# A change to a kernel

A Trainium2 kernel in raw Bass. Each change is traced through the code before it is run; then its result is given, and at the end why.

## The inputs

From the reference program:

~~~python
D_MODEL = 1024
BATCH = 1
SEQ = 256
DEPTH = 2
GRID_W = 64
CTX_LEN = 256
HEAD_DIM = 64
ATTN_HEADS = 8
KV_HEADS = 2
Q_PER_KV = ATTN_HEADS // KV_HEADS
ATTN_WIDTH = ATTN_HEADS * HEAD_DIM
KV_WIDTH = KV_HEADS * HEAD_DIM
WINDOW = 128
BLOCK = 128
FOURIER_GROUPS = 4
FOURIER_GROUP_DIM = 64
FOURIER_WIDTH = FOURIER_GROUPS * FOURIER_GROUP_DIM
CONV_GROUPS = 4
CONV_WIDTH = 256
CONV_TAPS = 3
MIX_WIDTH = ATTN_WIDTH + FOURIER_WIDTH + CONV_WIDTH
PROJ_SIZES = (ATTN_WIDTH, KV_WIDTH, KV_WIDTH, ATTN_WIDTH,
              FOURIER_WIDTH, FOURIER_WIDTH,
              CONV_WIDTH, CONV_WIDTH, CONV_WIDTH, CONV_WIDTH)
PROJ_WIDTH = 2 * ATTN_WIDTH + 2 * KV_WIDTH + 2 * FOURIER_WIDTH + 4 * CONV_WIDTH
ROPE_FREQS = HEAD_DIM // 4
ROPE_BASE = 10000.0
NORM_EPS = 1e-6
N_EVEN = (DEPTH + 1) // 2
N_ODD = DEPTH // 2
N_MOD = 9
D_FF = 2816
EPS = 1e-6
DA_HEADS = 4
DA_HD = 64
DA_VD = 2 * DA_HD
ML_HEADS = 4
ML_QK = 64
ML_V = 128
ML_CONV = 3
GLA_HEADS = 4
GLA_K = 128
CHUNK = 64
def setup_inputs(seed=0):
    out = dict(first_inputs(seed))
    for name, value in second_inputs(seed + 1).items():
        if name != "x":
            out[name + "_2"] = value
    return out
def setup_inputs(seed=0):
    import zlib
    import numpy as np
    out = dict(_drawn_inputs(seed))
    spreads = {}
    factors = {'b_mod': 3.092,
     'sink': 21.561,
     'conv_b': 8.0,
     'mlstm_conv_b_2': 3.831,
     'mlstm_norm_g_2': 3.322}
    for name, (base, spread) in spreads.items():
        noise = np.random.default_rng([zlib.crc32(name.encode()), seed]).standard_normal(out[name].shape)
        drawn = base * np.exp(spread * noise) if base else spread * noise
        out[name] = jnp.asarray(drawn.astype(out[name].dtype))
    for name, factor in factors.items():
        out[name] = (out[name] * factor).astype(out[name].dtype)
    return out
~~~

## The kernel

This version passes the check below. Parts that the changes do not touch are left out, as marked.

~~~python
import math
from contextlib import ExitStack
import numpy as np
import concourse.bass as bass
from concourse import mybir
F32 = mybir.dt.float32
U32 = mybir.dt.uint32
F32R = mybir.dt.float32r
ALU = mybir.AluOpType
ACT = mybir.ActivationFunctionType
AX = mybir.AxisListType
P = 128
D = 1024
KC = D // P
SEQ = 256
CTX = 256
NT = SEQ + CTX
TT = NT // P
DEPTH = 2
# ... lines 20 to 26 left out
FC = D_FF // P
# ... lines 28 to 32 left out
CHUNK = 64
# ... lines 34 to 36 left out
RING = 4
LEAD = 2
FH = FC // 2
SEG = 256
NEG = -1.0e30
def shape_constants():
# ... lines 43 to 49 left out
    for p in range(P):
        axis, half, f = (p % 64) // 32, (p % 32) // 16, p % 16
# ... lines 52 to 75 left out
    same = s // CHUNK == tq // CHUNK
# ... lines 77 to 96 left out
        self.kind, self.rises, self.kw, self.start = kind, rises, kw, {}
    def at(self, name, k=0):
        return self.start.get(name, 0) + k
def gemm_rises(n, per, evac, fed, sumsq):
    r = {"unit_done": n * per, "w_hi": n * per - (0 if fed else LEAD)}
    r["w_ready"] = r["w_hi"]
    for j in range(4):
        r[f"bank_free{j}"] = len(range(j // 2, n, 2)) if evac == "tok" else len(range(j, n, 4))
    if evac == "swiglu":
        r["g_hi_ready"] = r["g_ready"] = n // 2
    if sumsq:
        r["sq_ready"] = r["sq_used"] = n
        r["sums_clear"] = 1
    return r
def plan():
# ... lines 112 to 120 stand in the diff
    def norm(mode, nt, n=0, **kw):
        r = {"ms_sum": 1, "rms_ready": 1, "rstd_ready": 1}
        if mode == "pre":
            r.update({"t_ready": KC, "hi_ready": KC, "h_ready": KC})
        else:
            r["normed"] = KC * (nt // SEQ)
        add("norm", r, mode=mode, nt=nt, n=n, **kw)
    def feed(after=None):
        add("feed", {"w_hi": LEAD, "w_ready": LEAD}, after=after)
# ... lines 130 to 163 stand in the diff
    add("load", {"tokens_T": 8, **{f"bank_free{b}": 1 for b in range(8)}}, which=1)
# ... lines 165 to 179 stand in the diff
            gemm(w, 0, 8, "copy", dst=0)
            gemm(w, 1024, 2, "tok", dst=0)
            gemm(w, 1536, 4, "copy", dst=8)
            gemm(w, 2048, 2, "tok", dst=512)
            gemm(w, 2560, 4, "copy", dst=12, fed=False)
# ... lines 185 to 192 left out
            gemm(("even_w_out_2", 0), 0, 8, "resid", l=l, g=1, sumsq="resid")
        else:
            gemm(w, 0, 4, "copy", tok=(0, SEQ), dst=0)
            gemm(w, 512, 4, "copy", dst=4)
            gemm(w, 1024, 4, "tok", dst=0)
            gemm(w, 2048, 8, "copy", tok=(0, SEQ), dst=8, fed=False)
            add("odd", {"lr_done": 1, "lr_sb": 1, "z_done": 8, "z_sb": 8, "la_ln": 2, "cums": 8,
                        "c_exp": 8, "ckd": 8, "ckd_T": 8, "ckd_sb": 8, "st_done": 8, "st_sb": 8,
                        "x_exp": 8, "x_in": 8, "xkd_T": 8, "xkd_sb": 8, "a_done": 8, "a_sb": 8,
                        "u_done": 24, "u_sb": 24, "o_done": 1, "o_sb": 4, "r_silu": 1, "hsq": 4, "hsum": 4, "hms": 4, "hrms": 4,
# ... lines 203 to 209 stand in the diff
    for p in ph:
        p.start = dict(total)
        for k, v in p.rises.items():
            total[k] = total.get(k, 0) + v
    return ph, total
def build_program(nc, t, const, out):
    phases, total = plan()
    seen = {}
    with ExitStack() as stack:
        def sb(name, shape, dt=F32):
            return stack.enter_context(nc.sbuf_tensor(name, shape, dt))
        sizes = {"resid": KC * NT, "big": 24 * NT, "hT": KC * NT, "mixT": KC * NT, "vtok": TT * D, "stage": STAGE * KC * P,
                 "scr": 2 * RING * KC * P, "modw": 2 * KC * SEG}
# ... lines 223 to 227 left out
        sb("stretch", [P, sum(sizes.values())])
        def over(name, base, at, shape, dt=F32):
            return nc.alloc_sbuf_tensor_at(name, shape, dt, offset=base_of[base] + 4 * at)
        resid = over("resid", "resid", 0, [P, KC, NT])
        big = over("big", "big", 0, [P, 24 * NT])
        big3 = big[:, :].rearrange("p (c n) -> p c n", n=NT)
# ... lines 234 to 238 left out
        modw = over("modw", "modw", 0, [P, 2, KC, SEG])
        h_hi = over("h_hi", "hT", 0, [P, KC, NT], F32R)
        h_lo = over("h_lo", "mixT", 0, [P, KC, NT], F32R)
        g_hi = over("g_hi", "big", 0, [P, 12, NT], F32R)
        g_lo = over("g_lo", "big", 12 * NT, [P, 12, NT], F32R)
        w_hi = over("w_hi", "scr", 0, [P, RING, KC, P], F32R)
        w_lo = over("w_lo", "scr", 4096, [P, RING, KC, P], F32R)
        modb = sb("modb", [P, 2, SEG])
        modr = sb("modr", [P, 2, SEG])
# ... lines 248 to 252 left out
        svec = sb("svec", [P, 2, KC, 32])
        modT = [sb(f"modT{i}", [P, 24 if i < 2 else 72, 2]) for i in range(4)]
        modA = [sb(f"modA{i}", [P, 2 if i < 2 else 6, KC, 2]) for i in range(4)]
# ... lines 256 to 258 left out
        sg = work[:, 2560:3584].rearrange("p (s n) -> p s n", n=NT)
        gt = work[:, 3584:4096]
# ... lines 261 to 272 left out
        ps = stack.enter_context(nc.psum_tensor("ps", [P, 8, BANK], F32))
        sems = {}
        def S(name):
            if name not in sems:
                sems[name] = stack.enter_context(nc.semaphore(name))
            return sems[name]
        def up(ins, name, times=1, by=1):
            seen[name] = seen.get(name, 0) + times * by
            return ins.then_inc(S(name), by)
        def C(name):
            a, n = CONST_COLS[name]
            return cst[:, a:a + n]
        for n in list(total) + ["consts_in", "tokens_in", "zeroed", "eps_set", "dve_chain", "act_chain", "out_written"]:
            S(n)
        w_full = [S(f"w_full{s}") for s in range(STAGE)]
        mod_full = [S(f"mod_full{s}") for s in range(2)]
        ident = C("ident")
        ropeC, ropeS = C("rope")[:, 0:SEQ], C("rope")[:, SEQ:2 * SEQ]
        dftn = C("dftn").rearrange("p (t c n) -> p t c n", t=2, c=2)
        wmask = C("wmask").rearrange("p (t k) -> p t k", t=2)
        mmask = C("mmask").rearrange("p (d t k) -> p d t k", d=2, t=2)
        gmask = C("gmask").rearrange("p (d k) -> p d k", d=2)
        restart = C("restart").rearrange("p (d k) -> p d k", d=2)
        onesPP = ones[:, 0:P]
        xstage = vtok[:, :, :]
# ... lines 298 to 300 left out
        block = stack.enter_context(nc.Block())
        def weight(key):
            w = t[key[0]]
            for i in key[1:]:
                w = w[i]
            return w
        def evacuated(eng, p):
# ... lines 308 to 313 stand in the diff
                full -= 1
            if full > 1:
                with eng.Fori(0, full) as i:
                    yield i, range(step), full
            elif full == 1:
# ... lines 319 to 324 stand in the diff
                x = j * k["per"] + s + LEAD
                if rounds > 1 or k["fed"] or i * k["step"] * k["per"] + x < k["n"] * k["per"]:
                    yield x
        def sp_setup(eng, p):
            loads = 0
# ... lines 330 to 359 left out
                eng.dma_start(wgla[32 * d:32 * d + 16, :], t["gla_w_gate_2"][d]).then_inc(S("consts_in"), 16)
            loads += 2 + 8 + 4
            assert loads == CONST_LOADS
        CONST_LOADS = 33
        def sp_load(eng, p):
# ... lines 365 to 388 stand in the diff
                            eng.wait_ge(S("w_ready"), i * (step * per) + (u - STAGE + 1))
                        rows = slice(k["row0"], k["row0"] + KC)
                        if k["evac"] == "swiglu":
                            col = i * (2 * P) + (k["col0"] + (j // 2) * P + (j % 2) * D_FF)
                        elif k["evac"] == "tok":
                            col = i * (4 * P) + (k["col0"] + (2 * j + s) * P)
                        else:
                            col = i * (4 * P) + (k["col0"] + j * P)
                            first = k["row0"] + sum(ks[:s])
                            rows = slice(first, first + ks[s])
                        eng.dma_start(stage[:, u % STAGE, 0:rows.stop - rows.start, :], w3[:, rows, bass.ds(col, P)]).then_inc(w_full[u % STAGE], 16)
        def sp_store(eng, p):
            for tile in range(2):
                for half in range(2):
                    eng.wait_ge(S("out_sb"), 2 * tile + half + 1)
                    eng.dma_start(out[tile * P:(tile + 1) * P, half * 512:half * 512 + 512],
                                  vtok[:, tile, half * 512:half * 512 + 512]).then_inc(S("out_written"), 16)
            eng.wait_ge(S("out_written"), 64)
        mm, tr = nc.tensor.matmul, nc.tensor.transpose
        def pe_setup(eng, p):
            eng.wait_ge(S("consts_in"), 16 * CONST_LOADS)
            up(tr(ps[:, 0, 0:120], rows1[:, :], ident[0:120, 0:120]), "rows_T")
# ... lines 411 to 417 stand in the diff
                eng.wait_ge(S("normed"), p.at("normed"))
            evacuated(eng, p)
# ... lines 420 to 447 stand in the diff
            if p.at("rms_ready"):
                eng.wait_ge(S("rms_ready"), p.at("rms_ready"))
            up(mm(ps[:, 7, 0:nt], onesPP, sqsum[:, 0:nt], start=True, stop=True), "ms_sum")
        W_X = (("hi", "hi"), ("hi", "lo"), ("lo", "hi"))
        def pe_gemm(eng, p):
            k = p.kw
            a, b = k["tok"]
            ks, u0, per, step, evac = k["ks"], p.at("unit_done"), k["per"], k["step"], k["evac"]
# ... lines 456 to 490 stand in the diff
                for half in range(2):
                    for c in range(4):
                        last = tr(ps[:, 2 * tile + half, c * P:(c + 1) * P], hT[:, half * 4 + c, tile * P:(tile + 1) * P], ident)
                    up(last, "out_T")
# ... lines 495 to 500 left out
        def act_setup(eng, p):
# ... lines 502 to 504 left out
            for blk in range(2):
                up(act(svec[:, blk, :, 0:2], cols1[:, 16 * blk:16 * blk + 16].rearrange("p (v k) -> p k v", v=2), ACT.Silu), "s_ready")
        def act_load(eng, p):
            a = 0 if p.kw["which"] == 0 else SEQ
            for c in range(1, KC, 2):
                eng.wait_ge(S("tokens_T"), p.at("tokens_T", c + 1))
                up(act(resid[:, c, a:NT], ps[:, c, a:NT], ACT.Copy), f"bank_free{c}")
        def act_squares(eng, p):
# ... lines 513 to 515 left out
            if p.kw["after"] == "post" or p.at("normed"):
                eng.wait_ge(S("normed"), p.at("normed") - (KC * (nt // SEQ) if p.kw["after"] == "post" else 0))
            for c in range(KC):
                if p.kw["after"] == "load":
                    eng.wait_ge(S(f"bank_free{c}"), p.at(f"bank_free{c}"))
                else:
                    eng.wait_ge(S("normed"), p.at("normed") + (c + 1 - KC) * (nt // SEQ))
# ... lines 523 to 527 left out
        def act_norm(eng, p):
# ... lines 529 to 533 left out
            if mode == "pre":
                m = 2 * p.kw["block"] + p.kw["l"]
                for c in range(KC):
                    eng.wait_ge(S("t_ready"), p.at("t_ready", c + 1))
                    for v in range(nt // SEQ):
                        sh = modT[m][:, p.kw["n"] * 24 + c, v:v + 1]
                        cols = slice(v * SEQ, (v + 1) * SEQ)
                        last = act(h_hi[:, c, cols], tnorm[:, c % 3, cols], ACT.Identity, bias=sh, scale=1.0)
                    up(last, "hi_ready")
        def act_split(eng, u, i=0, turn=0, rounds=1):
            eng.wait_ge(w_full[u % STAGE], i * (16 * turn // STAGE) + (16 * (u // STAGE) + 16))
            if u >= RING:
                eng.wait_ge(S("unit_done"), i * turn + (u - RING + 1))
            up(act(w_hi[:, u % RING], stage[:, u % STAGE], ACT.Copy), "w_hi", rounds)
        def act_feed(eng, p):
            if p.kw["after"]:
                eng.wait_ge(S(p.kw["after"]), p.at(p.kw["after"]))
            for s in range(LEAD):
                act_split(eng, p.at("unit_done") + s)
# ... lines 553 to 555 left out
        def act_gemm(eng, p):
            k = p.kw
            a, b = k["tok"]
            n = b - a
            u0, per, step, evac = p.at("unit_done"), k["per"], k["step"], k["evac"]
            turn = per * step
            for i, js, rounds in turns(eng, k["n"], step, peel=not k["fed"]):
                for j in js:
                    for x in splits(p, i, j, rounds):
                        act_split(eng, u0 + x, i, turn, rounds)
                    if evac == "swiglu" and j % 2 == 0:
                        eng.wait_ge(S("unit_done"), i * turn + (u0 + j + 1))
                        eng.wait_ge(S(f"bank_free{j + 1}"), p.at(f"bank_free{j + 1}") + i)
                        up(act(sg[:, j // 2, 0:n], ps[:, j, 0:n], ACT.Silu), f"bank_free{j}", rounds)
# ... lines 570 to 576 stand in the diff
                        eng.wait_ge(S(f"bank_free{j}"), p.at(f"bank_free{j}") + i + 1)
                        src = big[:, :] if k["sumsq"] == "big" else resid[:, :, :].rearrange("p c n -> p (c n)")
                        act_square(eng, p, src[:, bass.ds(i * (4 * NT) + j * NT, n)], i, j, rounds)
        def tok_out(j, half):
            return ps[:, 2 * j + half, :].rearrange("p (a n) -> p a n", n=SEQ)
        def tok_dst(k, i, j, half):
            return vtok[:, 2 * half:2 * half + 2, bass.ds(i * (2 * SEQ) + (k["dst"] + j * SEQ), SEQ)]
        def gemm_dst(k, i, j, n):
            return big[:, bass.ds(i * (4 * NT) + (k["dst"] + j) * NT, n)]
# ... lines 586 to 590 left out
        V = nc.vector
# ... lines 592 to 595 left out
        def dve_setup(eng, p):
            for z in (svec[:, :, :, :], wfbd[:, :, :], modb[:, :, :], wgate[:, :, :], gateb[:, :], wlr[:, :, :]):
# ... lines 598 to 600 left out
            for i, (dst, n) in enumerate(((cols1, 120), (cols2, 47))):
                eng.wait_ge(S("rows_T"), i + 1)
                up(V.tensor_copy(dst[:, :], ps[:, i, 0:n]), "rows_sb")
            eng.wait_ge(S("consts_in"), 16 * CONST_LOADS)
            eng.wait_ge(S("rows_sb"), 2)
            link(V.tensor_scalar(nsink[:, :], sinkb[:, :], -1.0, None, ALU.mult))
        def dve_load(eng, p):
            a = 0 if p.kw["which"] == 0 else SEQ
# ... lines 609 to 624 stand in the diff
            evacuated(eng, p)
            def gcol(at):
                return cols1[:, at:at + KC].unsqueeze(2).broadcast_to([P, KC, 2])
            T, A = modT[m], modA[m]
            if blk == 0:
# ... lines 630 to 636 stand in the diff
            eng.wait_ge(S("mod_ready"), p.at("mod_ready", 1))
        def dve_norm(eng, p):
            nt, mode = p.kw["nt"], p.kw["mode"]
            eng.wait_ge(S("rms_ready"), p.at("rms_ready", 1))
            up(V.reciprocal(rstd[:, 0:nt], rms[:, 0:nt]), "rstd_ready")
            eng.wait_ge(S("rstd_ready"), p.at("rstd_ready", 1))
            halves = [slice(v * SEQ, (v + 1) * SEQ) for v in range(nt // SEQ)]
            if mode != "final":
                m = 2 * p.kw["block"] + p.kw["l"]
            def scaled(c):
                if c >= 3:
                    eng.wait_ge(S("h_ready"), p.at("h_ready", c - 2))
                for v, cols in enumerate(halves):
                    last = V.scalar_tensor_tensor(tnorm[:, c % 3, cols], resid[:, c, cols], modA[m][:, 2 * p.kw["n"] if p.kw["block"] else 0, c, v:v + 1],
                                                  rstd[:, cols], ALU.mult, ALU.mult)
                up(last, "t_ready")
            def low_part(c):
                eng.wait_ge(S("hi_ready"), p.at("hi_ready", c + 1))
                for v, cols in enumerate(halves):
                    sh = modT[m][:, p.kw["n"] * 24 + c, v:v + 1]
                    last = V.scalar_tensor_tensor(h_lo[:, c, cols], tnorm[:, c % 3, cols], sh, h_hi[:, c, cols].bitcast(F32), ALU.add, ALU.subtract)
                up(last, "h_ready")
# ... lines 659 to 665 left out
            for c in range(KC):
                for v, cols in enumerate(halves):
                    if mode == "post":
                        y = big3[:, c, cols]
                        link(V.scalar_tensor_tensor(y, y, modA[m][:, 1, c, v:v + 1], rstd[:, cols], ALU.mult, ALU.mult))
                        up(V.tensor_tensor(resid[:, c, cols], resid[:, c, cols], y, ALU.add), "normed")
                    else:
                        up(V.scalar_tensor_tensor(hT[:, c, cols], resid[:, c, cols], cols1[:, FINAL_G + c:FINAL_G + c + 1],
                                                  rstd[:, cols], ALU.mult, ALU.mult), "normed")
            eng.wait_ge(S("normed"), p.at("normed", KC * (nt // SEQ)))
        def dve_split(eng, u, i=0, turn=0, rounds=1):
            eng.wait_ge(S("w_hi"), i * turn + (u + 1))
            up(V.tensor_tensor(w_lo[:, u % RING], stage[:, u % STAGE], w_hi[:, u % RING].bitcast(F32), ALU.subtract), "w_ready", rounds)
        def dve_feed(eng, p):
            for s in range(LEAD):
                dve_split(eng, p.at("unit_done") + s)
        def dve_mixsplit(eng, p):
            for c in range(KC):
                eng.wait_ge(S("hi_ready"), p.at("hi_ready", c + 1))
                x = mixT[:, c, 0:p.kw["nt"]]
                up(V.tensor_tensor(h_lo[:, c, 0:p.kw["nt"]], x, h_hi[:, c, 0:p.kw["nt"]].bitcast(F32), ALU.subtract), "h_ready")
        def dve_gemm(eng, p):
            k = p.kw
            a, b = k["tok"]
# ... lines 690 to 725 stand in the diff
            up(nc.gpsimd.memset(sqsum[:, :], 0.0), "sums_clear")
            eng.wait_ge(S("sums_clear"), p.at("sums_clear", 1))
            for i, js, rounds in turns(eng, items, step):
                for j in js:
                    eng.wait_ge(S("sq_ready"), i * step + (p.at("sq_ready") + j + 1))
                    if p.at("sq_used") + j:
                        eng.wait_ge(S("sq_used"), i * step + (p.at("sq_used") + j))
                    up(nc.gpsimd.tensor_tensor(sqsum[:, 0:n], sqsum[:, 0:n], sq[:, j % 2, 0:n], ALU.add), "sq_used", rounds)
        def pool_squares(eng, p):
            if p.kw["after"] == "load":
                eng.wait_ge(S("tokens_T"), p.at("tokens_T"))
            pool_sums(eng, p, p.kw["nt"], KC, KC)
        def pool_gemm(eng, p):
            if p.kw["sumsq"]:
                eng.wait_ge(S("unit_done"), p.at("unit_done", 1))
                pool_sums(eng, p, p.kw["tok"][1] - p.kw["tok"][0], p.kw["n"], 4)
# ... lines 742 to 865 left out
        def conv3(y, x, w, bias, nt, done=None):
# ... lines 867 to 879 left out
        def dve_mix1(eng, p):
# ... lines 881 to 916 left out
            def gate(pair):
# ... lines 918 to 1259 left out
        def act_odd(eng, p):
# ... lines 1261 to 1276 left out
            for i in range(8):
# ... lines 1278 to 1280 left out
                for c in range(4):
                    cols = slice(c * CHUNK, (c + 1) * CHUNK)
# ... lines 1283 to 1293 left out
        def dve_odd(eng, p):
# ... lines 1295 to 1342 left out
            for h in range(GLA_HEADS):
                eng.wait_ge(S("hrms"), p.at("hrms", h + 1))
                rs = hT[:, 4 + h, 0:SEQ]
                link(V.reciprocal(rs, rs))
                for half in range(2):
                    o = mixT[:, 2 * h + half, 0:SEQ]
                    link(V.scalar_tensor_tensor(o, big3[:, 4 + h, half * SEQ:half * SEQ + SEQ], cols2[:, GLA_G + half:GLA_G + half + 1], rs,
                                                ALU.mult, ALU.mult))
                    last = V.tensor_tensor(o, o, big3[:, 8 + 2 * h + half, 0:SEQ], ALU.mult)
                up(last, "mix_done")
        def run(eng, stages):
            for p in phases:
                if p.kind in stages:
                    stages[p.kind](eng, p)
        @block.gpsimd
        def _(eng):
# ... lines 1359 to 1365 stand in the diff
                      "mix1": pe_mix1, "even": pe_even, "odd": pe_odd, "store": pe_store})
        @block.scalar
        def _(eng):
            run(eng, {"setup": act_setup, "load": act_load, "squares": act_squares, "feed": act_feed, "mixsplit": act_mixsplit, "norm": act_norm, "gemm": act_gemm,
                      "mix1": act_mix1, "even": act_even, "odd": act_odd, "store": act_store})
        @block.vector
        def _(eng):
            run(eng, {"setup": dve_setup, "load": dve_load, "feed": dve_feed, "mixsplit": dve_mixsplit, "mod": dve_mod, "modvec": dve_modvec, "norm": dve_norm,
                      "gemm": dve_gemm, "mix1": dve_mix1, "even": dve_even, "odd": dve_odd, "store": dve_store})
    for name, n in total.items():
        assert seen.get(name, 0) == n, (name, seen.get(name, 0), n)
INPUTS = ["x", "c", "ctx", "c_ctx", "w_mod", "b_mod", "g_pre", "g_post", "w_in", "w_out", "sink", "w_fourier", "conv_w",
          "conv_b", "c_2", "ctx_2", "c_ctx_2", "ada_w_2", "ada_b_2", "norm_g_2", "ffn_w_in_2", "ffn_w_out_2",
# ... lines 1379 to 1381 left out
def dram_views(ap):
    v = dict(ap)
    for n in ("x", "ctx", "ctx_2"):
# ... lines 1385 to 1417 left out
~~~

## The check

Each version is built for the chip and then run in the instruction-level simulator with its race detector on. The run must end, and the outputs must be finite and agree with the reference within bounds. A version can fail by a data race, a semaphore race, a deadlock, NaN or inf, wrong values, a read of memory that it has not written, or a refusal by the build. The simulator fills memory that was never written with NaN and refuses most reads of bytes that still belong to an earlier tile.

## Change 1, to the kernel above

~~~diff
--- before.py
+++ after.py
@@ -112,9 +112,19 @@
     ph = []
     def add(kind, rises, **kw):
         ph.append(Phase(kind, rises, **kw))
-    def gemm(w, col0, n, evac, tok=(0, NT), src="h", ks=(KC,), row0=0, fed=True, sumsq=None, **kw):
+    def gemm(w, col0, n, evac, tok=(0, NT), src="h", ks=(KC,), row0=0, fed=True, sumsq=None, hper=0, **kw):
         per = 2 if evac == "tok" else len(ks)
-        add("gemm", gemm_rises(n, per, evac, fed, sumsq), w=w, col0=col0, n=n, evac=evac, tok=tok, src=src, ks=ks,
+        r = gemm_rises(n, per, evac, fed, sumsq)
+        host = None
+        if hper:
+            host = dict(queue[0])
+            segs = hper * (n // 4)
+            queue[0]["seg0"] += segs
+            if queue[0]["seg0"] == queue[0]["segs"]:
+                queue.pop(0)
+            assert not queue or queue[0]["seg0"] < queue[0]["segs"]
+            r.update({"mod_rows": segs, "mod_cols": segs, "mod_sum0": segs // 2, "mod_sum1": segs // 2, "mod_kept": segs})
+        add("gemm", r, hper=hper, host=host, w=w, col0=col0, n=n, evac=evac, tok=tok, src=src, ks=ks,
             per=per, step=2 if evac == "tok" else 4, row0=row0, fed=fed, sumsq=sumsq, **kw)
     def squares(nt, after):
         add("squares", {"sq_ready": KC, "sq_used": KC, "sums_clear": 1}, nt=nt, after=after)
@@ -130,34 +140,40 @@
     def mixsplit(nt, after):
         feed(after)
         add("mixsplit", {"hi_ready": KC, "h_ready": KC}, nt=nt)
-    def mod(block, l):
-        segs = (3 if block == 0 else 9) * D // SEG
-        add("mod", {"mod_rows": segs, "mod_cols": segs, "bank_free4": segs // 2, "bank_free5": segs // 2,
-                    "bank_free6": segs}, block=block, l=l, segs=segs)
-        add("modvec", {"mod_ready": 1}, block=block, l=l)
+    queue = [dict(block=b, l=l, seg0=0, segs=(3, 9)[b] * D // SEG) for b in range(2) for l in range(DEPTH)]
+    def mod():
+        m = queue.pop(0)
+        segs = m["segs"]
+        add("mod", {"mod_rows": segs, "mod_cols": segs, "mod_sum0": segs // 2, "mod_sum1": segs // 2,
+                    "mod_kept": segs}, host=None, **m)
+    def modvec(block, l, parts=(0,)):
+        add("modvec", {"mod_ready": 1}, block=block, l=l, parts=parts)
     add("setup", {"rows_T": 2, "rows_sb": 2, "s_ready": 2})
     add("load", {"tokens_T": 8, **{f"bank_free{b}": 1 for b in range(8)}}, which=0)
     squares(NT, "load")
     for l in range(DEPTH):
         both = l < DEPTH - 1
         nt = NT if both else SEQ
-        mod(0, l)
-        feed()
+        if l == 0:
+            mod()
+            feed()
+        modvec(0, l)
         norm("pre", NT, block=0, l=l, n=0)
         if both:
             gemm(("w_in", l), 0, 4, "copy", dst=0)
-            gemm(("w_in", l), 512, 18, "copy", dst=4, fed=False)
+            gemm(("w_in", l), 512, 18, "copy", dst=4, fed=False, hper=2)
         else:
             gemm(("w_in", l), 0, 4, "copy", tok=(0, nt), dst=0)
+            add("fetch", {})
             gemm(("w_in", l), 512, 2, "copy", dst=4)
-            gemm(("w_in", l), 768, 16, "copy", tok=(0, nt), dst=6, fed=False)
+            gemm(("w_in", l), 768, 16, "copy", tok=(0, nt), dst=6, fed=False, hper=2)
         na = 16 if both else 8
         add("mix1", {"v_T": 1, "v_sb": 1, "k_swapped": 1, "roped": 1, "gates_done": 1, "scores_ready": 2 * na, "negmax_ready": 2 * na,
                      "probs_raw": 2 * na, "probs_ready": 2 * na, "probsT_done": 2 * na, "probsT_sb": 2 * na,
                      "pv_done": na, "att_gated": na // 2, "dft1": na // 4, "dft1_sb": na // 4, "dft2": 2, "dft2_sb": 2,
                      "dft3": 2, "dft3_gated": 2, "conv_done": 1}, l=l, both=both)
         mixsplit(nt, "att_gated")
-        gemm(("w_out", l), 0, 8, "copy", tok=(0, nt), dst=0, sumsq="big", fed=False)
+        gemm(("w_out", l), 0, 8, "copy", tok=(0, nt), dst=0, sumsq="big", hper=2)
         norm("post", nt, block=0, l=l)
         if both:
             squares(nt, "post")
@@ -165,15 +181,18 @@
     squares(NT, "load")
     for l in range(DEPTH):
         last = l == DEPTH - 1
-        mod(1, l)
-        feed()
-        def ffn(i, nt):
+        modvec(1, l, (0,) if l == 0 else (0, 1, 2))
+        def ffn(i, nt, hpers):
             norm("pre", nt, block=1, l=l, n=2 * i)
             for half in range(2):
-                gemm(("ffn_w_in_2", l, i), half * FH * P, 2 * FH, "swiglu", tok=(0, nt))
+                gemm(("ffn_w_in_2", l, i), half * FH * P, 2 * FH, "swiglu", tok=(0, nt), hper=hpers[2 * half])
                 gemm(("ffn_w_out_2", l, i), 0, KC, "resid", tok=(0, nt), src="g", ks=(6, 5), row0=half * FH, l=l, g=2 * i,
-                     sumsq="resid" if half else None, fed=not (i and half))
-        ffn(0, NT)
+                     sumsq="resid" if half else None, fed=not (last and i and half), hper=hpers[2 * half + 1])
+        if l == 0:
+            ffn(0, NT, (2, 2, 2, 0))
+            modvec(1, 0, (1, 2))
+        else:
+            ffn(0, NT, (0, 0, 0, 0))
         norm("pre", NT, block=1, l=l, n=1)
         w = ("even_w_in_2", 0) if l == 0 else ("odd_w_in_2", 0)
         if l == 0:
@@ -203,7 +222,7 @@
                         "mix_done": 4}, l=l)
             mixsplit(SEQ, "mix_done")
             gemm(("odd_w_out_2", 0), 0, 8, "resid", tok=(0, SEQ), l=l, g=1, sumsq="resid")
-        ffn(1, SEQ if last else NT)
+        ffn(1, SEQ if last else NT, (0, 0, 0, 0) if last else (2, 4, 2, 4))
     norm("final", SEQ)
     add("store", {"out_T": 4, "out_sb": 4})
     total = {}
@@ -308,6 +327,9 @@
             for b in range(8):
                 if p.at(f"bank_free{b}"):
                     eng.wait_ge(S(f"bank_free{b}"), p.at(f"bank_free{b}"))
+            for name in ("mod_sum0", "mod_sum1", "mod_kept"):
+                if p.at(name):
+                    eng.wait_ge(S(name), p.at(name))
         def turns(eng, n, step, peel=False):
             full = n // step
             if peel and n % step == 0:
@@ -319,6 +341,14 @@
                 yield 0, range(step), 1
             if n - full * step:
                 yield full, range(n - full * step), 1
+        def pairs(eng, segs):
+            yield 0, 1
+            with eng.Fori(1, segs // 2) as i:
+                yield i, segs // 2 - 1
+        def hosted(p, j, js):
+            k = p.kw
+            every = k["step"] // k["hper"] if k["hper"] else 0
+            return j // every if every and len(js) == k["step"] and j % every == 0 else None
         def splits(p, i, j, rounds):
             k = p.kw
             for s in range(k["per"]):
@@ -365,24 +395,36 @@
             if p.kw["which"] == 0:
                 for i, n in enumerate(("x", "ctx")):
                     eng.dma_start(xstage[:, 2 * i:2 * i + 2, :], t[n].rearrange("(a p) d -> p a d", p=P)).then_inc(S("tokens_in"), 16)
-            else:
-                eng.wait_ge(S("normed"), p.at("normed"))
-                eng.dma_start(xstage[:, 2:4, :], t["ctx_2"].rearrange("(a p) d -> p a d", p=P)).then_inc(S("tokens_in"), 16)
-        def sp_mod(eng, p):
-            blk, l, segs = p.kw["block"], p.kw["l"], p.kw["segs"]
+        def sp_segment(eng, p, i, per_turn, x):
+            m = p.kw["host"] or p.kw
+            blk, l = m["block"], m["l"]
             w = (t["w_mod"], t["ada_w_2"])[blk][l].rearrange("(k p) n -> p k n", p=P)
             b = (t["b_mod"], t["ada_b_2"])[blk]
-            with eng.Fori(0, segs // 2) as i:
-                for par in range(2):
-                    eng.wait_ge(S(f"bank_free{4 + par}"), p.at(f"bank_free{4 + par}") + i)
-                    eng.dma_start(modw[:, par], w[:, :, bass.ds(i * (2 * SEG) + par * SEG, SEG)]).then_inc(mod_full[par], 16)
-                    eng.dma_start(modb[0:2, par, :], b[l:l + 1, bass.ds(i * (2 * SEG) + par * SEG, SEG)].broadcast_to([2, SEG])).then_inc(mod_full[par], 16)
+            par = x % 2
+            cols = bass.ds((i * per_turn + (m["seg0"] + x)) * SEG, SEG)
+            before = p.at(f"mod_sum{par}") + x // 2
+            if before or not isinstance(i, int):
+                eng.wait_ge(S(f"mod_sum{par}"), i * (per_turn // 2) + before)
+            eng.dma_start(modw[:, par], w[:, :, cols]).then_inc(mod_full[par], 16)
+            eng.dma_start(modb[0:2, par, :], b[l:l + 1, cols].broadcast_to([2, SEG])).then_inc(mod_full[par], 16)
+        def sp_mod(eng, p):
+            for i, _ in pairs(eng, p.kw["segs"]):
+                for x in range(2):
+                    sp_segment(eng, p, i, 2, x)
+        def sp_fetch(eng, p):
+            eng.wait_ge(S("normed"), p.at("normed"))
+            for a in range(2):
+                eng.dma_start(big3[:, 6 + 4 * a:10 + 4 * a, SEQ:NT], t["ctx_2"][a * P:(a + 1) * P, :]
+                              .rearrange("p (c n) -> p c n", n=SEQ)).then_inc(S("tokens_in"), 16)
         def sp_gemm(eng, p):
             k = p.kw
             w, ks, u0, per, step = weight(k["w"]), k["ks"], p.at("unit_done"), k["per"], k["step"]
             w3 = w.rearrange("(k p) n -> p k n", p=P)
             for i, js, _ in turns(eng, k["n"], step):
                 for j in js:
+                    x = hosted(p, j, js)
+                    if x is not None:
+                        sp_segment(eng, p, i, k["hper"], x)
                     for s in range(per):
                         u = u0 + j * per + s
                         if u >= STAGE:
@@ -411,7 +453,7 @@
             up(tr(ps[:, 1, 0:47], rows2[:, :], ident[0:47, 0:47]), "rows_T")
         def pe_load(eng, p):
             which = p.kw["which"]
-            eng.wait_ge(S("tokens_in"), 32 + 16 * which)
+            eng.wait_ge(S("tokens_in"), 32 + 32 * which)
             if which == 0:
                 eng.wait_ge(S("rows_sb"), 2)
             else:
@@ -420,28 +462,39 @@
             for c in range(KC):
                 tiles = range(4) if which == 0 else (2, 3)
                 for a in tiles:
-                    last = tr(ps[:, c, a * P:(a + 1) * P], xstage[:, a, c * P:(c + 1) * P], ident)
+                    if which == 0:
+                        tokens = xstage[:, a, c * P:(c + 1) * P]
+                    else:
+                        tokens = big3[:, 6 + 4 * (a - 2) + c // 2, SEQ + (c % 2) * P:SEQ + (c % 2) * P + P]
+                    last = tr(ps[:, c, a * P:(a + 1) * P], tokens, ident)
                 up(last, "tokens_T")
+        def pe_rows(eng, p, i, per_turn, x, rounds):
+            m = p.kw["host"] or p.kw
+            par = x % 2
+            eng.wait_ge(mod_full[par], i * (16 * per_turn) + (16 * p.at("mod_rows") + 32 * (x // 2) + 32))
+            if p.at(f"mod_sum{par}") + x // 2 or not isinstance(i, int):
+                eng.wait_ge(S(f"mod_sum{par}"), i * (per_turn // 2) + (p.at(f"mod_sum{par}") + x // 2))
+            for k in range(KC):
+                j = k % 4
+                last = mm(ps[32 * j:32 * j + 32, 4 + par, 0:SEG], svec[:, m["block"], k, :], modw[:, par, k, :], start=k < 4, stop=k >= 4)
+            up(last, "mod_rows", rounds)
+        def pe_cols(eng, p, i, per_turn, x, rounds):
+            par = x % 2
+            eng.wait_ge(S(f"mod_sum{par}"), i * (per_turn // 2) + (p.at(f"mod_sum{par}") + x // 2 + 1))
+            if p.at("mod_kept") + x or not isinstance(i, int):
+                eng.wait_ge(S("mod_kept"), i * per_turn + (p.at("mod_kept") + x))
+            for c in range(2):
+                last = mm(ps[:, 6, 2 * c:2 * c + 2], modr[:, par, c * P:(c + 1) * P], C("modsel"), start=True, stop=True)
+            up(last, "mod_cols", rounds)
         def pe_mod(eng, p):
-            blk, segs = p.kw["block"], p.kw["segs"]
-            if p.at("mod_rows") == 0:
-                eng.wait_ge(S("s_ready"), 2)
+            segs = p.kw["segs"]
+            eng.wait_ge(S("s_ready"), 2)
             evacuated(eng, p)
-            with eng.Fori(0, segs // 2) as i:
-                for par in range(2):
-                    eng.wait_ge(mod_full[par], i * 32 + (p.at("mod_rows") * 16 + 32))
-                    eng.wait_ge(S(f"bank_free{4 + par}"), p.at(f"bank_free{4 + par}") + i)
-                    for k in range(KC):
-                        j = k % 4
-                        last = mm(ps[32 * j:32 * j + 32, 4 + par, 0:SEG], svec[:, blk, k, :], modw[:, par, k, :],
-                                  start=k < 4, stop=k >= 4)
-                    up(last, "mod_rows", segs // 2)
-                for par in range(2):
-                    eng.wait_ge(S(f"bank_free{4 + par}"), p.at(f"bank_free{4 + par}") + i + 1)
-                    eng.wait_ge(S("bank_free6"), p.at("bank_free6") + 2 * i + par)
-                    for c in range(2):
-                        last = mm(ps[:, 6, 2 * c:2 * c + 2], modr[:, par, c * P:(c + 1) * P], C("modsel"), start=True, stop=True)
-                    up(last, "mod_cols", segs // 2)
+            for i, rounds in pairs(eng, segs):
+                for x in range(2):
+                    pe_rows(eng, p, i, 2, x, rounds)
+                for x in range(2):
+                    pe_cols(eng, p, i, 2, x, rounds)
         def pe_norm(eng, p):
             nt = p.kw["nt"]
             eng.wait_ge(S("sq_used"), p.at("sq_used"))
@@ -456,35 +509,66 @@
             w_part = {"hi": w_hi, "lo": w_lo}
             x_part = {"hi": h_hi, "lo": h_lo} if k["src"] == "h" else {"hi": g_hi, "lo": g_lo}
             x_ready, x_chunks = ("h_ready", KC) if k["src"] == "h" else ("g_ready", FH)
+            def weights(i, u):
+                eng.wait_ge(S("w_ready"), i * (step * per) + (u + 1))
+            def operand(x):
+                eng.wait_ge(S(x_ready), p.at(x_ready) - x_chunks + x + 1)
+            def chunk(j, u, c, x):
+                for wp, xp in W_X:
+                    last = mm(ps[:, j, 0:b - a], w_part[wp][:, u % RING, c, :], x_part[xp][:, x, a:b],
+                              start=x == 0 and wp == xp, stop=x == sum(ks) - 1 and wp == "lo")
+                return last
+            def product(i, j, rounds):
+                for s, kc in enumerate(ks):
+                    u = u0 + j * per + s
+                    weights(i, u)
+                    if s == 0:
+                        eng.wait_ge(S(f"bank_free{j}"), p.at(f"bank_free{j}") + i)
+                    for c in range(kc):
+                        x = sum(ks[:s]) + c
+                        if j == 0:
+                            operand(x)
+                        last = chunk(j, u, c, x)
+                    up(last, "unit_done", rounds)
+            def product_pair(i, rounds):
+                for j in range(2):
+                    weights(i, u0 + j)
+                    eng.wait_ge(S(f"bank_free{j}"), p.at(f"bank_free{j}") + i)
+                for x in range(KC):
+                    operand(x)
+                    for j in range(2):
+                        last = chunk(j, u0 + j, x, x)
+                        if x == KC - 1:
+                            up(last, "unit_done", rounds)
+            def token_pair(i, j, rounds):
+                u = u0 + 2 * j
+                weights(i, u)
+                weights(i, u + 1)
+                operand(KC - 1)
+                for tile in range(TT):
+                    bank = 2 * j + tile // 2
+                    if tile % 2 == 0:
+                        eng.wait_ge(S(f"bank_free{bank}"), p.at(f"bank_free{bank}") + i)
+                    for c in range(KC):
+                        for wp, xp in W_X:
+                            last = mm(ps[:, bank, (tile % 2) * SEQ:(tile % 2) * SEQ + SEQ], x_part[xp][:, c, tile * P:(tile + 1) * P],
+                                      w_part[wp][:, u % RING:u % RING + 2, c, :], start=c == 0 and wp == xp, stop=c == KC - 1 and wp == "lo")
+                up(last, "unit_done", rounds, by=2)
             for i, js, rounds in turns(eng, k["n"], step):
+                paired = evac != "tok" and per == 1 and len(js) >= 2
                 for j in js:
-                    for s in range(per):
-                        u = u0 + j * per + s
-                        eng.wait_ge(S("w_ready"), i * (step * per) + (u + 1))
+                    x = hosted(p, j, js)
+                    if x is not None:
+                        pe_rows(eng, p, i, k["hper"], x, rounds)
                     if evac == "tok":
-                        sl = (u - 1) % RING
-                        eng.wait_ge(S("h_ready"), p.at("h_ready"))
-                        for tile in range(TT):
-                            bank = 2 * j + tile // 2
-                            if tile % 2 == 0:
-                                eng.wait_ge(S(f"bank_free{bank}"), p.at(f"bank_free{bank}") + i)
-                            for c in range(KC):
-                                for wp, xp in W_X:
-                                    last = mm(ps[:, bank, (tile % 2) * SEQ:(tile % 2) * SEQ + SEQ], x_part[xp][:, c, tile * P:(tile + 1) * P],
-                                              w_part[wp][:, sl:sl + 2, c, :], start=c == 0 and wp == xp, stop=c == KC - 1 and wp == "lo")
-                        up(last, "unit_done", rounds, by=2)
-                        continue
-                    eng.wait_ge(S(f"bank_free{j}"), p.at(f"bank_free{j}") + i)
-                    for s, kc in enumerate(ks):
-                        u = u0 + j * per + s
-                        for c in range(kc):
-                            x = sum(ks[:s]) + c
-                            if j == 0:
-                                eng.wait_ge(S(x_ready), p.at(x_ready) - x_chunks + x + 1)
-                            for wp, xp in W_X:
-                                last = mm(ps[:, j, 0:b - a], w_part[wp][:, u % RING, c, :], x_part[xp][:, x, a:b],
-                                          start=x == 0 and wp == xp, stop=x == sum(ks) - 1 and wp == "lo")
-                        up(last, "unit_done", rounds)
+                        token_pair(i, j, rounds)
+                    elif paired and j < 2:
+                        if j == 0:
+                            product_pair(i, rounds)
+                    else:
+                        product(i, j, rounds)
+                    if x is not None:
+                        pe_cols(eng, p, i, k["hper"], x, rounds)
         def pe_store(eng, p):
             eng.wait_ge(S("normed"), p.at("normed"))
             for tile in range(2):
@@ -570,7 +654,7 @@
                     elif evac == "tok":
                         eng.wait_ge(S("unit_done"), i * turn + (u0 + 2 * j + 2))
                         up(act(tok_dst(k, i, j, 0), tok_out(j, 0), ACT.Copy), f"bank_free{2 * j}", rounds)
-                    elif evac == "copy" and j % 2:
+                    elif evac == "copy" and j % 2 and not k["sumsq"]:
                         eng.wait_ge(S("unit_done"), i * turn + (u0 + j + 1))
                         up(act(gemm_dst(k, i, j, n), ps[:, j, 0:n], ACT.Copy), f"bank_free{j}", rounds)
                     if k["sumsq"]:
@@ -609,16 +693,22 @@
             for c in range(0, KC, 2):
                 eng.wait_ge(S("tokens_T"), p.at("tokens_T", c + 1))
                 up(V.tensor_copy(resid[:, c, a:NT], ps[:, c, a:NT]), f"bank_free{c}")
+        def dve_rows(eng, p, i, per_turn, x, rounds):
+            par = x % 2
+            eng.wait_ge(S("mod_rows"), i * per_turn + (p.at("mod_rows") + x + 1))
+            up(V.tensor_tensor(modr[:, par, :], ps[:, 4 + par, 0:SEG], modb[:, par, :], ALU.add), f"mod_sum{par}", rounds)
+        def dve_cols(eng, p, i, per_turn, x, rounds):
+            m = p.kw["host"] or p.kw
+            flat = modT[2 * m["block"] + m["l"]][:, :, :].rearrange("p c v -> p (c v)")
+            eng.wait_ge(S("mod_cols"), i * per_turn + (p.at("mod_cols") + x + 1))
+            up(V.tensor_copy(flat[:, bass.ds(i * (4 * per_turn) + 4 * (m["seg0"] + x), 4)], ps[:, 6, 0:4]), "mod_kept", rounds)
         def dve_mod(eng, p):
-            segs, m = p.kw["segs"], 2 * p.kw["block"] + p.kw["l"]
-            flat = modT[m][:, :, :].rearrange("p c v -> p (c v)")
-            with eng.Fori(0, segs // 2) as i:
-                for par in range(2):
-                    eng.wait_ge(S("mod_rows"), p.at("mod_rows") + 2 * i + par + 1)
-                    up(V.tensor_tensor(modr[:, par, :], ps[:, 4 + par, 0:SEG], modb[:, par, :], ALU.add), f"bank_free{4 + par}", segs // 2)
-                for par in range(2):
-                    eng.wait_ge(S("mod_cols"), p.at("mod_cols") + 2 * i + par + 1)
-                    up(V.tensor_copy(flat[:, bass.ds(i * 8 + par * 4, 4)], ps[:, 6, 0:4]), "bank_free6", segs // 2)
+            segs = p.kw["segs"]
+            for i, rounds in pairs(eng, segs):
+                for x in range(2):
+                    dve_rows(eng, p, i, 2, x, rounds)
+                for x in range(2):
+                    dve_cols(eng, p, i, 2, x, rounds)
         def dve_modvec(eng, p):
             blk, l = p.kw["block"], p.kw["l"]
             m = 2 * blk + l
@@ -630,7 +720,7 @@
                 V.scalar_tensor_tensor(A[:, 0], T[:, 8:16, :], 1.0, gcol(G_PRE + 8 * l), ALU.add, ALU.mult)
                 last = V.tensor_tensor(A[:, 1], T[:, 16:24, :], gcol(G_POST + 8 * l), ALU.mult)
             else:
-                for i in range(3):
+                for i in p.kw["parts"]:
                     V.scalar_tensor_tensor(A[:, 2 * i], T[:, 24 * i + 8:24 * i + 16, :], 1.0, gcol(NORM_G + 24 * l + 8 * i), ALU.add, ALU.mult)
                     last = V.tensor_scalar(A[:, 2 * i + 1], T[:, 24 * i + 16:24 * i + 24, :], 1.0 if i == 1 else 0.5, None, ALU.mult)
             up(last, "mod_ready")
@@ -690,36 +780,43 @@
             n = b - a
             u0, per, step, evac = p.at("unit_done"), k["per"], k["step"], k["evac"]
             turn = per * step
+            def evacuate(i, j, rounds):
+                if evac in ("copy", "swiglu") and not k["sumsq"] and (j % 2) != (evac == "swiglu"):
+                    return
+                eng.wait_ge(S("unit_done"), i * turn + (u0 + j * per + per))
+                if evac == "swiglu":
+                    eng.wait_ge(S(f"bank_free{j - 1}"), p.at(f"bank_free{j - 1}") + i + 1)
+                    eng.wait_ge(S("g_ready"), i * 2 + (p.at("g_ready") + j // 2))
+                    up(V.tensor_tensor(gt[:, 0:n], sg[:, j // 2, 0:n], ps[:, j, 0:n], ALU.mult), f"bank_free{j}", rounds)
+                    cols = bass.ds(i * (2 * NT) + (j // 2) * NT, n)
+                    hi, lo = (g[:, :, :].rearrange("p c n -> p (c n)")[:, cols] for g in (g_hi, g_lo))
+                    eng.wait_ge(S(f"bank_free{j}"), p.at(f"bank_free{j}") + i + 1)
+                    up(V.tensor_copy(hi, gt[:, 0:n]), "g_hi_ready", rounds)
+                    eng.wait_ge(S("g_hi_ready"), i * 2 + (p.at("g_hi_ready") + j // 2 + 1))
+                    up(V.tensor_tensor(lo, gt[:, 0:n], hi.bitcast(F32), ALU.subtract), "g_ready", rounds)
+                elif evac == "resid":
+                    gate = modA[2 + k["l"]][:, :, :, :].rearrange("p s c v -> p (s c v)")
+                    for v in range(n // SEQ):
+                        cols = bass.ds(i * (4 * NT) + j * NT + v * SEQ, SEQ)
+                        rs = resid[:, :, :].rearrange("p c n -> p (c n)")[:, cols]
+                        at = (2 * k["g"] + 1) * KC * 2 + j * 2 + v
+                        last = V.scalar_tensor_tensor(rs, ps[:, j, v * SEQ:(v + 1) * SEQ], gate[:, bass.ds(i * 8 + at, 1)], rs,
+                                                      ALU.mult, ALU.add)
+                    up(last, f"bank_free{j}", rounds)
+                elif evac == "tok":
+                    up(V.tensor_copy(tok_dst(k, i, j, 1), tok_out(j, 1)), f"bank_free{2 * j + 1}", rounds)
+                else:
+                    up(V.tensor_copy(gemm_dst(k, i, j, n), ps[:, j, 0:n]), f"bank_free{j}", rounds)
             for i, js, rounds in turns(eng, k["n"], step, peel=not k["fed"]):
                 for j in js:
+                    seg = hosted(p, j, js)
+                    if seg is not None:
+                        dve_rows(eng, p, i, k["hper"], seg, rounds)
                     for x in splits(p, i, j, rounds):
                         dve_split(eng, u0 + x, i, turn, rounds)
-                    if evac != "resid" and evac != "tok" and (j % 2) != (evac == "swiglu"):
-                        continue
-                    eng.wait_ge(S("unit_done"), i * turn + (u0 + j * per + per))
-                    if evac == "swiglu":
-                        eng.wait_ge(S(f"bank_free{j - 1}"), p.at(f"bank_free{j - 1}") + i + 1)
-                        eng.wait_ge(S("g_ready"), i * 2 + (p.at("g_ready") + j // 2))
-                        up(V.tensor_tensor(gt[:, 0:n], sg[:, j // 2, 0:n], ps[:, j, 0:n], ALU.mult), f"bank_free{j}", rounds)
-                        cols = bass.ds(i * (2 * NT) + (j // 2) * NT, n)
-                        hi, lo = (g[:, :, :].rearrange("p c n -> p (c n)")[:, cols] for g in (g_hi, g_lo))
-                        eng.wait_ge(S(f"bank_free{j}"), p.at(f"bank_free{j}") + i + 1)
-                        up(V.tensor_copy(hi, gt[:, 0:n]), "g_hi_ready", rounds)
-                        eng.wait_ge(S("g_hi_ready"), i * 2 + (p.at("g_hi_ready") + j // 2 + 1))
-                        up(V.tensor_tensor(lo, gt[:, 0:n], hi.bitcast(F32), ALU.subtract), "g_ready", rounds)
-                    elif evac == "resid":
-                        gate = modA[2 + k["l"]][:, :, :, :].rearrange("p s c v -> p (s c v)")
-                        for v in range(n // SEQ):
-                            cols = bass.ds(i * (4 * NT) + j * NT + v * SEQ, SEQ)
-                            rs = resid[:, :, :].rearrange("p c n -> p (c n)")[:, cols]
-                            at = (2 * k["g"] + 1) * KC * 2 + j * 2 + v
-                            last = V.scalar_tensor_tensor(rs, ps[:, j, v * SEQ:(v + 1) * SEQ], gate[:, bass.ds(i * 8 + at, 1)], rs,
-                                                          ALU.mult, ALU.add)
-                        up(last, f"bank_free{j}", rounds)
-                    elif evac == "tok":
-                        up(V.tensor_copy(tok_dst(k, i, j, 1), tok_out(j, 1)), f"bank_free{2 * j + 1}", rounds)
-                    else:
-                        up(V.tensor_copy(gemm_dst(k, i, j, n), ps[:, j, 0:n]), f"bank_free{j}", rounds)
+                    evacuate(i, j, rounds)
+                    if seg is not None:
+                        dve_cols(eng, p, i, k["hper"], seg, rounds)
         def pool_sums(eng, p, n, items, step):
             if p.at("ms_sum"):
                 eng.wait_ge(S("ms_sum"), p.at("ms_sum"))
@@ -1359,7 +1456,7 @@
             run(eng, {"squares": pool_squares, "gemm": pool_gemm})
         @block.sync
         def _(eng):
-            run(eng, {"setup": sp_setup, "load": sp_load, "mod": sp_mod, "gemm": sp_gemm, "store": sp_store})
+            run(eng, {"setup": sp_setup, "load": sp_load, "fetch": sp_fetch, "mod": sp_mod, "gemm": sp_gemm, "store": sp_store})
         @block.tensor
         def _(eng):
             run(eng, {"setup": pe_setup, "load": pe_load, "mod": pe_mod, "norm": pe_norm, "gemm": pe_gemm,
~~~

### Trace

1. The hunks in order.
- `plan`/`gemm`: adds `hper`, `host`, the `mod_*` rises and a queue of modulation segments. `mod_sum0/1` and `mod_kept` replace `bank_free4/5/6` for mod. The `feed()` calls shrink, a `fetch` phase appears, `modvec` takes `parts`, and the last `fed` changes.
- `evacuated` gains three waits. `pairs` and `hosted` are new.
- SP: `sp_segment` and `sp_fetch` (ctx_2 now goes into `big3` chunks 6..13, columns 256..511).
- PE: `pe_load` source, `pe_rows` (banks 4, 5), `pe_cols` (bank 6), and gemm as `product`, `product_pair` and `token_pair`.
- ACT no longer copies when `sumsq` is set. DVE gets `dve_rows`, `dve_cols` and `evacuate`. `modvec` loops over parts. The SP stage table gains `fetch`.

2. Does the queue balance? The entries are 12, 12, 36, 36 segments. `mod()` pops (0,0). Layer 0: n=18, hper=2 gives 2*4=8, and `w_out` gives 2*2=4, so 12 and (0,1) is popped. Layer 1: 16 gives 8, plus 4, so (1,0) has 12. `ffn(0, NT, (2,2,2,0))` gives 10+4+10=24, reaching 36. `ffn(1, NT, (2,4,2,4))` gives 10+8+10+8=36 for (1,1). Every pop is exact.

3. Are the values there when used? `modvec(1, 0, (0,))` reads T[8:24], which is segments 0..11 at two chunks each, and exactly 12 are done. The shift for n=0 is chunks 0..7. Parts 1 and 2 come after all 36. The first FFN's gate index 2*g+1 = 1 is written by part 0. DVE's `evacuated` in modvec waits `mod_kept`. No early read.

4. Hosted turns under different peeling. SP and PE use `turns(n, step)`. DVE peels when `fed` is false. For n=16 DVE takes three loop turns and then `i=3, range(4)`, where `len(js) == k["step"]` still hosts. For n=18 and 22 the remainder has two items and hosts on no engine. With n=8 fed, all use a loop of two. The segment sequences agree.

5. Counts on `mod_full[par]`. Each segment adds 32. Before a phase, par has received 32*(mod_rows/2) = 16*mod_rows. Turn i adds 16*per_turn. For hper=4, x=2, i=1 the wait is 64+base+32+32, i.e. the fourth segment of par 0: 128. The two DMAs on one semaphore are awaited at their full joint total. The next pair is issued only after `mod_sum{par}`, so no later DMA can fill an earlier count.

6. Buffer reuse. `sp_segment` overwrites `modw`/`modb` after `mod_sum{par}` of the previous use. DVE had waited `mod_rows`, so PE has finished with modw, and the sum itself read modb. `modr[par]` is rewritten after DVE's own wait for `mod_cols`. Bank 4+par is rewritten after `mod_sum`, bank 6 after `mod_kept`. In `pairs`, rows 0, rows 1, cols 0, cols 1 follow the same order on PE and DVE. Closed.

7. Can SP, PE and DVE block each other? With hper=2, per=1, DVE at j=2 needs PE's rows x=1, then splits next-turn unit 0. SP must first pass `sp_segment` x=0 of the next turn, which waits for mod_sum0 from j=0 of this turn, already done. With hper=4, per=2, DVE at j=3 needs next-turn units 0 and 1; the SP segment in front waits for x=2's sum, made at j=2. Crossing to a following hper=2 gemm is the same. The pair at j=0 needs units 0 and 1, both split two units earlier, and bank 1 of the previous turn. No cycle.

8. Feeding. `w_out` of layer 0 is now fed, and its last splits need units of the next gemm. SP issues those before `fetch`, since fetch stands after the four-unit gemm. Fetch waits `normed` of layer 0's post norm, which needs nothing later from SP. `w_out` of layer 1 feeds the first FFN gemm; SP has nothing to do in load 1. The final gemm is unfed. Rises match `n*per - LEAD`.

9. `product_pair`. Chunks alternate between banks 0 and 1, so the accumulation groups lie in different banks, as the Trainium skill's PSUM page requires of two open groups that both use `start` on the same quadrants. `unit_done` rises at x=7 for j=0, then j=1. Ring slot u+2 is written after `unit_done >= u-1`, a slot the pair does not read. `token_pair` uses u%RING, equal to the old (u-1)%RING; unit totals stay even, so the slot is 0 or 2.

10. Evacuation. With `sumsq="big"` DVE now copies all four banks and ACT none; the `bank_free` rises are unchanged and ACT's square waits for `bank_free{j}`. For swiglu, even j returns and odd j proceeds. For copy without sumsq, odd j returns and ACT takes it. Correct.

11. The context tokens. Source row p of tile a splits into four runs of 256. PE reads chunk c//2, offset (c%2)*128, the right features. The two DMAs bring the count to 64, matching `32 + 32 * which`. Layer 0's data in chunks 6 and 7 was last read by the post norm, covered by `normed`. Layer 1's gemms write chunks 6 and up only at columns 0..255, and chunks 4..5 in full. `w_out` writes columns 0..255. The body of mix1 is left out, so its use of those columns cannot be seen.

12. Banks 4..6 around load 1. `pe_load` enters through `evacuated`, now with the mod names. Afterwards hosted rows do not wait for `bank_free4`, but PE passes `sq_used` in the norm, whose squares waited on every bank. Closed.

13. Is mix1 safe before a hosting `w_out`? At j=0 `pe_rows` precedes `operand`, so it does not wait for `h_ready`; only mod_full and mod_sum stand in front. If mix1's last results lie in banks 4 or 5 and are unread, this collides. SP may also fill `modw` during mix1. The bank choice, and any scratch over `modw`, are in lines left out. The printed `modw` has its own size entry. This stays the open place.

14. Weighing. Counts, indices and orders close on the printed lines. The riskiest new access is the bank 4 write by `pe_rows` in `w_out` right after mix1. Its reuse against the modulation work is closed by the `mod_sum{par}` wait, while its order against mix1 cannot be seen. The forecast is a pass, with a data race as the main alternative.

Verdict before the run: it passes the check (chance of passing: 70 in 100).

### Result

The version passed the check.

## Why change 1 passed

A near version failed with a data race:

~~~text
RaceCondition: Single-core race (core 0)
WRITE(modw_56) without proper synchronization with prior op WRITE(modw_56) that updates mod_full0 to 16, but this WRITE only waited on mod_full0 >= 0. Both are SDMA packets (numbered per (queue, engine) ring, over the whole run, in the order their producers registered them): prior is packets on HWDGE queue of SP (qSPDynamicHW) engines 0,1,2,3,4,5,6,7,8,9,10,11,12,13,14,15 (#35 on engine 0); current is packets on HWDGE queue of SP (qSPDynamicHW) engines 0,1,2,3,4,5,6,7,8,9,10,11,12,13,14,15 (#39 on engine 0): same ring (engine 0), but no packet from #35 up to (not including) #39 carries DMB or  [cut]
[cut]
~~~

From that version to this one:

~~~diff
--- before.py
+++ after.py
@@ -342,4 +342,8 @@
             if n - full * step:
                 yield full, range(n - full * step), 1
+        def pairs(eng, segs):
+            yield 0, 1
+            with eng.Fori(1, segs // 2) as i:
+                yield i, segs // 2 - 1
         def hosted(p, j, js):
             k = p.kw
@@ -400,10 +404,10 @@
             cols = bass.ds((i * per_turn + (m["seg0"] + x)) * SEG, SEG)
             before = p.at(f"mod_sum{par}") + x // 2
-            if before:
+            if before or not isinstance(i, int):
                 eng.wait_ge(S(f"mod_sum{par}"), i * (per_turn // 2) + before)
             eng.dma_start(modw[:, par], w[:, :, cols]).then_inc(mod_full[par], 16)
             eng.dma_start(modb[0:2, par, :], b[l:l + 1, cols].broadcast_to([2, SEG])).then_inc(mod_full[par], 16)
         def sp_mod(eng, p):
-            with eng.Fori(0, p.kw["segs"] // 2) as i:
+            for i, _ in pairs(eng, p.kw["segs"]):
                 for x in range(2):
                     sp_segment(eng, p, i, 2, x)
@@ -469,5 +473,5 @@
             par = x % 2
             eng.wait_ge(mod_full[par], i * (16 * per_turn) + (16 * p.at("mod_rows") + 32 * (x // 2) + 32))
-            if p.at(f"mod_sum{par}") + x // 2:
+            if p.at(f"mod_sum{par}") + x // 2 or not isinstance(i, int):
                 eng.wait_ge(S(f"mod_sum{par}"), i * (per_turn // 2) + (p.at(f"mod_sum{par}") + x // 2))
             for k in range(KC):
@@ -478,5 +482,5 @@
             par = x % 2
             eng.wait_ge(S(f"mod_sum{par}"), i * (per_turn // 2) + (p.at(f"mod_sum{par}") + x // 2 + 1))
-            if p.at("mod_kept") + x:
+            if p.at("mod_kept") + x or not isinstance(i, int):
                 eng.wait_ge(S("mod_kept"), i * per_turn + (p.at("mod_kept") + x))
             for c in range(2):
@@ -487,9 +491,9 @@
             eng.wait_ge(S("s_ready"), 2)
             evacuated(eng, p)
-            with eng.Fori(0, segs // 2) as i:
+            for i, rounds in pairs(eng, segs):
                 for x in range(2):
-                    pe_rows(eng, p, i, 2, x, segs // 2)
+                    pe_rows(eng, p, i, 2, x, rounds)
                 for x in range(2):
-                    pe_cols(eng, p, i, 2, x, segs // 2)
+                    pe_cols(eng, p, i, 2, x, rounds)
         def pe_norm(eng, p):
             nt = p.kw["nt"]
@@ -701,9 +705,9 @@
         def dve_mod(eng, p):
             segs = p.kw["segs"]
-            with eng.Fori(0, segs // 2) as i:
+            for i, rounds in pairs(eng, segs):
                 for x in range(2):
-                    dve_rows(eng, p, i, 2, x, segs // 2)
+                    dve_rows(eng, p, i, 2, x, rounds)
                 for x in range(2):
-                    dve_cols(eng, p, i, 2, x, segs // 2)
+                    dve_cols(eng, p, i, 2, x, rounds)
         def dve_modvec(eng, p):
             blk, l = p.kw["block"], p.kw["l"]
~~~

The easiest place to break is the first modulation phase, where `modw[:, par]` is refilled on every trip. There `p.at("mod_sum0")` and `x // 2` are both 0, so `before` is 0.

The near version tested only `if before:` inside `eng.Fori(0, ...)`. The body is emitted once, so the skipped wait was missing on every trip, including those where `i` is 1 or more. Its message fits: the write of `modw` that brings `mod_full0` to 16 is followed by another write that "only waited on mod_full0 >= 0". Likely these are the fills of trips 0 and 1.

Here `pairs` yields trip 0 as a plain 0, where no earlier use exists. Trips 1 to 5 run in the `Fori`, where `not isinstance(i, int)` forces `mod_sum{par} >= i`. That count rises only after DVE has waited for `mod_rows`, which follows PE's reads of `modw`, which follow the full `mod_full` count.

Hosted segments come after the first 12, so `before` is positive there. The same repair covers banks 4 and 5 in `pe_rows` and bank 6 in `pe_cols`; what their missing waits alone would report is not run.

The deciding rule, that DMAs on one queue are not ordered and need a completion wait, comes from the Trainium skill on DMA. The message applies it.

The trace in hindsight. The forecast was right. Step 6 decided it: refills come "after `mod_sum{par}` of the previous use". It states the order without testing the guard that emits the wait, so the case of `before` equal to 0 inside a loop, the near version's fault, was never traced.

Step 3 is false in "T[8:24], which is segments 0..11": at two chunks a segment, chunks 8 to 23 are segments 4 to 11. The conclusion stands, since 12 segments are done.

Steps 11 and 13 rest partly on the left-out body of mix1. For the simulator, the pass settles the doubts about banks 4 and 5, `modw` and the context columns; on a chip they are not run.

To carry over. When a wait is left out under a build-time test of its base count, check whether the code sits in a runtime loop: a base of 0 removes the wait from every trip, so a DMA refill of a buffer that no other wait orders needs the wait kept in the loop, whether or not the first trip is peeled.
